# A change to a kernel

A Trainium2 kernel in raw Bass. Each change is traced through the code before it is run; then its result is given, and at the end why.

## The inputs

From the reference program:

~~~python
D_MODEL = 1024
BATCH = 1
SEQ = 512
DEPTH = 1
GLA_HEADS = 4
GLA_DK = 128
GLA_DV = 256
GLA_GATE_RANK = 16
GLA_TAU = 16.0
GLA_CHUNK = 64
NSA_HEADS = 8
NSA_GROUPS = 2
NSA_REP = NSA_HEADS // NSA_GROUPS
NSA_DH = 64
NSA_CMP_LEN = 32
NSA_CMP_STRIDE = 16
NSA_SLC_LEN = 64
NSA_N_SEL = 16
NSA_WINDOW = 512
NSA_Q_BLOCK = 128
D_FF = 2816
RMS_EPS = 1e-6
NEG = -1e30
GLA_QK_W = GLA_HEADS * GLA_DK
GLA_V_W = GLA_HEADS * GLA_DV
NSA_Q_W = NSA_HEADS * NSA_DH
NSA_KV_W = NSA_GROUPS * NSA_DH
NSA_GATE_W = NSA_HEADS * 3
IN_SPLITS = (GLA_QK_W, GLA_QK_W, GLA_V_W, GLA_V_W, GLA_GATE_RANK,
             NSA_Q_W, NSA_KV_W, NSA_KV_W, NSA_KV_W, NSA_KV_W, NSA_KV_W, NSA_KV_W,
             NSA_GATE_W, D_MODEL, D_MODEL)
IN_WIDTH = 4 * GLA_QK_W // 2 + 2 * GLA_V_W + GLA_GATE_RANK + NSA_Q_W + 6 * NSA_KV_W + NSA_GATE_W + 2 * D_MODEL
GRID_W = 64
D_MIX = D_MODEL
D_CONV = D_MIX // 2
D_ATTN = D_MIX - D_CONV
HEAD_DIM = 64
N_HEADS = D_ATTN // HEAD_DIM
CONV_WIDTH = 31
def setup_inputs(seed=0):
    out = dict(first_inputs(seed))
    for name, value in second_inputs(seed + 1).items():
        if name != "x":
            out[name + "_2"] = value
    return out
def setup_inputs(seed=0):
    import zlib
    import numpy as np
    out = dict(_drawn_inputs(seed))
    spreads = {}
    factors = {'nsa_cmp_pe_k': 8.0,
     'norm1_g_2': 8.0,
     'q_norm_g_2': 8.0,
     'k_norm_g_2': 8.0,
     'rpb_2': 8.0,
     'dw_bias_2': 20.001,
     'conv_ln_g_2': 29.197,
     'conv_ln_b_2': 31.276,
     'norm2_g_2': 5.865}
    for name, (base, spread) in spreads.items():
        noise = np.random.default_rng([zlib.crc32(name.encode()), seed]).standard_normal(out[name].shape)
        drawn = base * np.exp(spread * noise) if base else spread * noise
        out[name] = jnp.asarray(drawn.astype(out[name].dtype))
    for name, factor in factors.items():
        out[name] = (out[name] * factor).astype(out[name].dtype)
    return out
~~~

## The kernel

This version passes the check below. Parts that the changes do not touch are left out, as marked.

~~~python
from contextlib import ExitStack
import numpy as np
import concourse.bass as bass
from concourse import mybir
ALU = mybir.AluOpType
ACT = mybir.ActivationFunctionType
F32 = mybir.dt.float32
F32R = mybir.dt.float32r
I32 = mybir.dt.int32
AX = mybir.AxisListType
P = 128
S = 512
TT = S // P
D = 1024
KD = D // P
FF = 2816
KF = FF // P
# ... lines 18 to 27 left out
GW, GR, NAC = 64, 8, 16
# ... lines 29 to 38 left out
PHASES = [("in1", GRR, KD), ("r", KD, KD), ("mgn", 2 * KD, KD), ("pg", KD, KD), ("pn", KD, KD // 2),
          ("out1", KD, KD), ("gu1", 2 * KF, KD), ("dn1", KD, KF),
          ("in2", 20, KD), ("out2", KD, KD), ("gu2", 2 * KF, KD), ("dn2", KD, KF)]
CB = 8
CW = CB * P
FIRST, ROW = 16512, 512
NBANK = 4
class Phase:
    def __init__(self, name, nt, k, c0, t0, b0):
        self.name, self.nt, self.k, self.c0, self.t0, self.b0 = name, nt, k, c0, t0, b0
        if k == CB // 2:
            self.starts4 = [0, CB]
        else:
            self.starts4 = [n * k + j for n in range(4) for j in range(0, k, CB)]
# ... lines 53 to 55 left out
    def chunk_of(self, tile, k):
        if self.k == CB // 2:
            return tile // 2, (tile % 2) * self.k + k
        return tile * (self.nc4 // 4) + k // CB, k % CB
    def last_chunk(self, tile):
        return self.chunk_of(tile, self.k - 1)[0] + 1
# ... lines 62 to 68 left out
PH, NCHUNK, NTILE, NBLOCK = plan()
# ... lines 70 to 124 left out
def grid_bias(rpb):
    out = np.full((QC, GR, 3, NH, KC, GR), NEG, np.float32)
    for pat, i in enumerate((0, 1, 3)):
        for c in range(QC):
            col = QC * i + c
            first = min(max(col - NAC // 2, 0), GW - NAC)
            k0, b0 = first - KEY_BASE[i], first - col + NAC - 1
# ... lines 132 to 134 left out
def two_blocks_kernel(nc, A):
    with ExitStack() as ctx:
# ... lines 137 to 139 left out
        def sem(name):
            if name not in sems:
                sems[name] = ctx.enter_context(nc.semaphore(name))
            return sems[name]
# ... lines 144 to 148 left out
        xT = sb("xT", [P, KD, S])
        raw = sb("raw", [P, 2, CW])
        wH = sb("wH", [P, 2, CW], F32R)
        wL = sb("wL", [P, 2, CW], F32R)
# ... lines 153 to 207 left out
        with ExitStack() as ffn:
            fH = sb("fH", [P, KF, S], F32R, ffn)
            fL = sb("fL", [P, KF, S], F32R, ffn)
# ... lines 211 to 234 left out
        B = [ctx.enter_context(nc.psum_tensor(f"bank{i}", [P, S], F32)) for i in range(8)]
# ... lines 236 to 258 left out
        R_UNITS = (5, 3, 5, 3)
# ... lines 260 to 269 left out
        def in1_bank(t):
            return {4: 6, 5: 7, 6: 5, 7: 4}.get(t, t % NBANK)
        def gu1_bank(t):
            return {4: 6, 5: 7, 6: 5, 7: 4}.get(t, (PH["gu1"].t0 + t) % NBANK)
        block = ctx.enter_context(nc.Block())
        @block.sync
        def _(sp):
            def load(c_slot, c_wait, block0):
                if c_wait is not None:
                    sp.wait_ge(sem("w_lo"), c_wait)
                sp.dma_start(raw[:, c_slot, :], A["w"][:, bass.ds(block0 * P, CW)])\
                    .then_inc(sem(f"w_landed{c_slot}"), 16)
            def grid_bias(n):
                sp.dma_start(bmk[:, n // 2, (n % 2) * 4:(n % 2) * 4 + 4, :], A["bias"][:, n // 2, (n % 2) * 4:(n % 2) * 4 + 4, :])\
                    .then_inc(sem("bias_landed"), 16)
            for p in PH.values():
                n4 = p.nt // 4
                if p.c0 == 0:
                    def x_tile(kt):
                        sp.dma_start(xT[:, kt, :], A["x"][kt * P:(kt + 1) * P, :]).then_inc(sem(f"x_landed{kt}"), 16)
                    x_tile(0)
                    sp.dma_start(raw[:, 0, 0:HALF], A["w"][:, 0:HALF]).then_inc(sem("first_landed"), 16)
                    x_tile(1)
                    sp.dma_start(raw[:, 0, HALF:CW], A["w"][:, HALF:CW]).then_inc(sem("w_landed0"), 16)
                    load(1, None, p.starts4[1])
                    for kt in range(2, KD):
                        x_tile(kt)
                    sp.dma_start(ct[:, 0:2 * P], A["ct"][:, 0:2 * P]).then_inc(sem("ones_landed"), 16)
                    for j in range(2, 4):
                        load(j % 2, j - 1, p.starts4[j])
                if p.name == "in2":
                    for j in range(p.nt):
                        load((p.c0 + j) % 2, p.c0 + j - 1, p.b0 + j * CB)
                        if j == 3:
                            sp.wait_ge(sem("ffn1_done"), 1)
                            grid_bias(0)
                        if 3 <= j < 8:
                            grid_bias(j - 2)
                    continue
                with sp.Fori(1 if p.c0 == 0 else 0, n4) as it:
                    for j in range(p.nc4):
                        load((p.c0 + j) % 2, it * p.nc4 + (p.c0 + j - 1), it * p.blocks4 + (p.b0 + p.starts4[j]))
# ... lines 312 to 321 stand in the diff
                pool.wait_ge(sem("w_hi"), n)
                pool.tensor_tensor(wL[:, c_slot, :], raw[:, c_slot, :], wH[:, c_slot, :].bitcast(F32),
                                   ALU.subtract).then_inc(sem("w_lo"), 1)
            def lows(c0, c1):
                with pool.Fori(0, (c1 - c0) // 2) as it:
                    for j in range(2):
                        low((c0 + j) % 2, it * 2 + (c0 + j + 1))
                if (c1 - c0) % 2:
                    low((c1 - 1) % 2, c1)
            i2 = PH["in2"].c0
            m = PH["mgn"].c0 + 2
            pool.wait_ge(sem("first_hi"), 1)
            pool.tensor_tensor(wL[:, 0, 0:HALF], raw[:, 0, 0:HALF], wH[:, 0, 0:HALF].bitcast(F32), ALU.subtract)\
                .then_inc(sem("first_lo"), 1)
            pool.wait_ge(sem("w_hi"), 1)
            pool.tensor_tensor(wL[:, 0, HALF:CW], raw[:, 0, HALF:CW], wH[:, 0, HALF:CW].bitcast(F32), ALU.subtract)\
                .then_inc(sem("w_lo"), 1)
            low(1, 2)
            lows(2, m)
            links = 0
            def linked(ins):
                nonlocal links
                links += 1
                ins.then_inc(sem("pool_link"), 1)
                pool.wait_ge(sem("pool_link"), links)
            def head_root(h):
                pool.wait_ge(sem("gla_rs"), 2)
                rs, t = rs4[:, h, :], nx[:]
                linked(pool.tensor_tensor(t, rs, rs, ALU.mult))
                linked(pool.tensor_tensor(t, t, bT[:, h, :], ALU.mult))
                linked(pool.tensor_scalar(t, t, -0.25, 0.75, ALU.mult, ALU.add))
# ... lines 353 to 373 left out
            def add_taps(t, n):
                for u in range(t, t + n):
                    pool.wait_ge(sem("conv_mul"), u + 1)
                    pool.wait_ge(sem("conv_add"), u + 1)
                    pool.tensor_tensor(yT[:, 3, :], yT[:, 3, :], tmp[:, u % 2, :], ALU.add)\
# ... lines 379 to 383 left out
            lows(PH["out2"].c0 + 2, NCHUNK)
        @block.scalar
        def _(act):
            act.dma_start(pv[:], A["pv"]).then_inc(sem("pv_landed"), 16)
            act.preload_act_table_set("natural_log_exp_and_others")
            def high(c_slot, landed, used):
                act.wait_ge(sem(f"w_landed{c_slot}"), landed)
                if used is not None:
                    act.wait_ge(sem("chunk_done"), used)
                act.activation(wH[:, c_slot, :], raw[:, c_slot, :], ACT.Copy).then_inc(sem("w_hi"), 1)
            def ahead(p, j, it=0, last=False):
                if last and p.c0 + p.nc4 * (p.nt // 4 - 1) + j + 2 >= NCHUNK:
                    act.wait_ge(sem("chunk_done"), it * p.nc4 + (p.c0 + j + 1))
# ... lines 397 to 400 left out
                act.wait_ge(sem("chunk_done"), it * p.nc4 + (p.c0 + j + 1))
                act.activation(wH[:, s, :], raw[:, s, :], ACT.Copy).then_inc(sem("w_hi"), 1)
            def ahead_beside(p, j, it, per):
                s = (p.c0 + j) % 2
                act.wait_ge(sem(f"w_landed{s}"), it * (per * 8) + 16 * ((p.c0 + j) // 2 + 2))
                act.wait_ge(sem("chunk_done"), it * per + (p.c0 + j + 1))
                act.activation(wH[:, s, :], raw[:, s, :], ACT.Copy).then_inc(sem("w_hi"), 1)
            def gemm(p, evict=None, mid=None, sums=None):
                def body(it, tiles, base, last=False, mid=None):
                    q = 0
                    for t in range(tiles):
                        while q < p.last_chunk(t):
                            if sums is not None and q == p.last_chunk(t) - 1:
                                act.wait_ge(sem("chunk_done"), it * p.nc4 + (p.c0 + q + 1))
                                square(sums * KD + t, lambda: B[(p.t0 + t) % NBANK][:], it)
                            ahead(p, base * p.nc4 // 4 + q, it, last)
                            q += 1
                        if mid is not None and t < 2:
                            mid[t]()
                        if evict is not None:
                            evict(it, base + t)
                n4 = p.nt // 4
                if mid is not None:
                    body(0, 4, 0, mid=mid)
                    with act.Fori(1, n4) as it:
                        body(it, 4, 0)
                elif p.name == PHASES[-1][0]:
                    with act.Fori(0, n4 - 1) as it:
                        body(it, 4, 0)
                    body(n4 - 1, 4, 0, True)
                else:
                    with act.Fori(0, n4) as it:
                        body(it, 4, 0)
                if p.nt % 4:
                    body(0, p.nt % 4, n4 * 4)
# ... lines 436 to 446 left out
            def high_of_x(use, gain, ready=None, norm=None, beside=False, kts=range(KD)):
                for kt in kts:
                    if ready is not None:
                        act.wait_ge(sem(ready), kt + 1)
                    act.activation(aH[:, kt, :], xT[:, kt, :], ACT.Copy, scale=vec(gain, kt))\
                        .then_inc(sem(use + "_hi"), 1)
                    if beside:
                        square(norm * KD + kt, lambda: xT[:, kt, :])
                for kt in range(KD if norm is not None and not beside else 0):
                    square(norm * KD + kt, lambda: xT[:, kt, :])
            def load_constants(part):
                a, b = ((2 * P + (NCT - 2 * P) * (part + u) // 3) for u in range(2))
                act.dma_start(ct[:, a:b], A["ct"][:, a:b]).then_inc(sem("ct_landed"), 16)
            def load_compression():
                act.dma_start(wa2[:], A["wa2"]).then_inc(sem("small_landed"), 16)
                for name, dst in (("w2k", w2k), ("w2v", w2v)):
                    act.dma_start(dst[:], A[name]).then_inc(sem("small_landed"), 16)
            def high_of_first(kt):
                act.wait_ge(sem(f"x_landed{kt}"), 16)
                act.activation(aH[:, kt, :], xT[:, kt, :], ACT.Copy, scale=vec("g_mix_pre", kt)).then_inc(sem("h1_hi"), 1)
            def squares_of_x(a, b):
                for n in range(a, b):
                    if n >= 2:
                        act.wait_ge(sem("sq_used"), n - 1)
                    act.activation(B[6 + n % 2][:], xT[:, n, :], ACT.Square).then_inc(sem("sq_ready"), 1)
            act.wait_ge(sem("first_landed"), 16)
            act.activation(wH[:, 0, 0:HALF], raw[:, 0, 0:HALF], ACT.Copy).then_inc(sem("first_hi"), 1)
# ... lines 474 to 476 left out
            act.activation(wH[:, 0, HALF:CW], raw[:, 0, HALF:CW], ACT.Copy).then_inc(sem("w_hi"), 1)
# ... lines 478 to 495 left out
            rsqrt(1, B[4][:], D, (sem("sum_ready"), 1))
# ... lines 497 to 500 left out
            for j in range(4):
# ... lines 502 to 504 left out
                if j == 2:
                    act.dma_start(w1k[:], A["w1k"].rearrange("p (l o) -> p l o", o=DH)).then_inc(sem("small_landed"), 16)
                if j == 3:
                    act.dma_start(w1v[:], A["w1v"].rearrange("p (l o) -> p l o", o=DH)).then_inc(sem("small_landed"), 16)
# ... lines 509 to 537 left out
            act.wait_ge(sem("bank_free"), NBANK + PH["r"].t0)
# ... lines 539 to 570 left out
            def tanh_of_r(n):
                act.wait_ge(sem("bank_free"), NBANK + PH["mgn"].t0)
# ... lines 573 to 615 left out
            for kt in range(KD):
                if kt == OG_ROOM:
                    act.wait_ge(sem("chunk_done"), PH["mgn"].c0 + 2 * KD)
# ... lines 619 to 621 left out
            def gate(dst, tiles):
                act.wait_ge(sem("bank_free"), NBANK + PH["mgn"].t0 + tiles)
# ... lines 624 to 629 left out
            gemm(PH["pg"], mid=(lambda: gate(sg, KD), gate_and_split))
            def high_mix(it, t):
                act.wait_ge(sem("pn_mix"), it * 4 + (t + 1))
                act.activation(aH[:, bass.ds(it * 4 + t, 1), :], B[(PH["pn"].t0 + t) % NBANK][:].unsqueeze(1), ACT.Copy)\
                    .then_inc(sem("mix1_hi"), 1)
            gemm(PH["pn"], high_mix)
            act.preload_act_table_set("natural_log_exp_and_others")
            gemm(PH["out1"], sums=1)
            rsqrt(2, narrow(B[4]), D, (sem("sum_ready"), 2), root, narrow(B[5]))
# ... lines 639 to 643 left out
            for kt in range(KD):
                square(2 * KD + kt, lambda: xT[:, kt, :])
                if kt == 1:
                    ahead(PH["gu1"], 2)
            def swiglu(p, tag, norm, by_k=False):
# ... lines 649 to 651 left out
                def high_f(it, j):
                    act.wait_ge(sem(tag + "_f"), it * 2 + (j + 1))
                    act.activation(fH[:, bass.ds(it * 2 + j, 1), :], tmp[:, j, :].unsqueeze(1), ACT.Copy)\
# ... lines 655 to 687 left out
            swiglu(PH["gu1"], "ff1", (3, B[5][:], D, (sem("sum_ready"), 3), nr[:], B[4][:]), True)
            act.preload_act_table_set("natural_log_exp_and_others")
            gemm(PH["dn1"], sums=3)
            rsqrt(4, narrow(B[4]), D, (sem("sum_ready"), 4), root, narrow(B[5]))
# ... lines 692 to 694 left out
            def evicted(t):
                act.wait_ge(sem("bank_free"), NBANK + p.t0 + t + 1)
# ... lines 697 to 749 left out
            rsqrt(5, B[6][:], D, (sem("sum_ready"), 5), nr[:], B[5][:])
# ... lines 751 to 831 left out
            def square_and_high(t):
                square(n5 + 4 + t, lambda: xT[:, t, :], wait=(sem("bank_free"), NBANK + q.t0 + t + 1))
                if t == 4:
                    act.wait_ge(sem("out2_conv"), 1)
                act.activation(aH[:, (t + 4) % KD, :], xT[:, t, :], ACT.Copy, scale=vec("g_norm2", t)).then_inc(sem("h4_hi"), 1)
# ... lines 837 to 847 left out
            swiglu(PH["gu2"], "ff2", (7, B[4][:], D, (sem("sum_ready"), 8), nr[:], B[5][:]))
            gemm(PH["dn2"])
        @block.tensor
        def _(pe):
            def tile_products(p, it, base, tiles, H, L, first=None, mid=None, turn=0, after=None, order=None, alone=None, idle=False):
                for t in range(tiles):
                    if mid is not None and t == 2:
                        mid()
                    if not idle:
                        pe.wait_ge(sem("bank_free"), it * 4 + (p.t0 + base + t + 1))
                    bank = B[(p.t0 + base + t) % NBANK] if alone is None else alone
                    for k in range(p.k):
                        q, b = p.chunk_of(t, k)
                        q += base * p.nc4 // 4
                        s = (p.c0 + q) % 2
                        if b == 0:
                            pe.wait_ge(sem("w_lo"), it * p.nc4 + (p.c0 + q + 1))
                        if first is not None and t == 0:
                            name, base_ = first if isinstance(first, tuple) else (first, 0)
                            pe.wait_ge(sem(name), base_ + k + 1)
                        block_ = slice(b * P, (b + 1) * P) if order is None else slice(order[k] * P, (order[k] + 1) * P)
                        hi, lo = wH[:, s, block_], wL[:, s, block_]
                        ka = (k + turn) % p.k if order is None else order[k]
                        pe.matmul(bank[:], hi, H[:, ka, :], start=(k == 0), stop=False)
                        pe.matmul(bank[:], hi, L[:, ka, :], start=False, stop=False)
                        mm = pe.matmul(bank[:], lo, H[:, ka, :], start=False, stop=(k == p.k - 1))
                        if b == CB - 1 or k == p.k - 1 and p.k != CB // 2:
                            mm.then_inc(sem("chunk_done"), 1)
                        if after is not None and t == 0:
                            after(k)
            def gemm(p, H=aH, L=aL, first=None, mid=None, turn=0):
                n4 = p.nt // 4
                if first is not None:
                    tile_products(p, 0, 0, 4, H, L, first, mid, turn)
                with pe.Fori(0 if first is None else 1, n4) as it:
                    tile_products(p, it, 0, 4, H, L, turn=turn)
                if p.nt % 4:
                    tile_products(p, 0, n4 * 4, p.nt % 4, H, L)
            def beside(p, it, per, banks, units, ago):
                for u in units:
# ... lines 888 to 890 left out
                    if k == 0:
                        pe.wait_ge(sem("bank_free"), it * per + (NBANK + p.t0 + t - ago))
                        pe.wait_ge(sem("w_lo"), it * per + (p.c0 + t + 1))
                    hi, lo = wH[:, s, k * P:(k + 1) * P], wL[:, s, k * P:(k + 1) * P]
# ... lines 895 to 897 left out
                    if k == KD - 1:
                        mm.then_inc(sem("chunk_done"), 1)
# ... lines 900 to 926 left out
            def group(g, tiles=4, **kw):
                tile_products(p, 0, 4 * g, tiles, aH, aL, **kw)
            pe.wait_ge(sem("bank_free"), NBANK)
            for k in range(KD):
                s = k // 2 % 2
                blocks_ = [slice((k % 2 * 4 + t) * P, (k % 2 * 4 + t + 1) * P) for t in range(4)]
# ... lines 933 to 937 left out
                for t in range(4):
                    pe.matmul(B[t][:], wH[:, s, blocks_[t]], aH[:, k, :], start=(k == 0), stop=False)
                if k == 0:
                    pe.wait_ge(sem("first_lo"), 1)
                else:
                    pe.wait_ge(sem("w_lo"), k // 2 + 1)
                for t in range(4):
                    pe.matmul(B[t][:], wL[:, s, blocks_[t]], aH[:, k, :], start=False, stop=False)
                pe.wait_ge(sem("h1_lo"), k + 1)
                for t in range(4):
                    mm = pe.matmul(B[t][:], wH[:, s, blocks_[t]], aL[:, k, :], start=False, stop=(k == KD - 1))
                if k % 2:
                    mm.then_inc(sem("chunk_done"), 1)
# ... lines 951 to 953 left out
            for t in range(4, 8):
                if t == 7:
                    pe.wait_ge(sem("bank_free"), NBANK + 1)
                tile_products(p, 0, t, 1, aH, aL, alone=B[in1_bank(t)], idle=True)
            group(2)
            pe.wait_ge(sem("ct_landed"), 48)
            pe.wait_ge(sem("bank_free"), NBANK + p.t0 + 8)
# ... lines 961 to 967 left out
            for i, w1 in enumerate((w1k, w1v)):
                for l in range(CL):
                    for g in range(NG):
                        r = slice(g * DH, (g + 1) * DH)
# ... lines 972 to 984 left out
            for g in range(NG):
                r = slice(g * DH, (g + 1) * DH)
# ... lines 987 to 994 left out
            pe.wait_ge(sem("bank_free"), NBANK + PH["r"].t0)
            pe.wait_ge(sem("b_ready"), GH)
            pe.wait_ge(sem("attn_zero"), 1)
            with pe.Fori(0, GH) as h:
                at = [0]
                def gate_products():
                    n = R_UNITS[at[0]]
                    first = sum(R_UNITS[:at[0]])
                    beside(PH["r"], h, 2, (3,), range(first, first + n), 0)
# ... lines 1004 to 1016 left out
                for t in range(TT):
                    c = slice(t * P, (t + 1) * P)
# ... lines 1019 to 1023 left out
                for c in range(NCH - 1):
                    r = slice((c % 2) * CH, (c % 2) * CH + CH)
# ... lines 1026 to 1030 left out
                for e in range(2):
                    ec = slice(e * P, (e + 1) * P)
                    for t in range(TT):
                        pe.matmul(B[e][:, t * P:(t + 1) * P], vS[:, t, ec], attnT[:, t, :], start=True, stop=(t == 0),
                                  skip_group_check=True)
                        for c in (2 * t, 2 * t + 1):
                            if c:
                                cc = slice(c * CH, (c + 1) * CH)
# ... lines 1039 to 1047 left out
            rows = [slice(g * DH, (g + 1) * DH) for g in range(NG)]
# ... lines 1049 to 1104 left out
            pe.wait_ge(sem("bank_free"), NBANK + PH["mgn"].t0)
# ... lines 1106 to 1121 left out
            gemm(PH["pg"], first="og_lo")
            pe.wait_ge(sem("on_lo"), KD // 2)
            gemm(PH["pn"], onH, onL)
            gemm(PH["out1"], first=("bank_free", NBANK + PH["pn"].t0))
# ... lines 1126 to 1130 left out
            for k in range(KD):
                s = (p.c0 + k // 2) % 2
                if k % 2 == 0:
                    pe.wait_ge(sem("w_lo"), p.c0 + k // 2 + 1)
                blocks_ = [slice((k % 2 * 4 + t) * P, (k % 2 * 4 + t + 1) * P) for t in range(4)]
                pe.wait_ge(sem("h2_hi"), k + 1)
                for t in range(4):
                    if k == 0:
                        pe.wait_ge(sem("bank_free"), p.t0 + t + 1)
                    pe.matmul(B[gu1_bank(t)][:], wH[:, s, blocks_[t]], aH[:, k, :], start=(k == 0), stop=False)
                    pe.matmul(B[gu1_bank(t)][:], wL[:, s, blocks_[t]], aH[:, k, :], start=False, stop=False)
                pe.wait_ge(sem("h2_lo"), k + 1)
                for t in range(4):
                    mm = pe.matmul(B[gu1_bank(t)][:], wH[:, s, blocks_[t]], aL[:, k, :], start=False, stop=(k == KD - 1))
                if k % 2:
                    mm.then_inc(sem("chunk_done"), 1)
            for t in range(4, 8):
                if t == 6:
                    pe.wait_ge(sem("bank_free"), NBANK + p.t0 + 1)
                tile_products(p, 0, t, 1, aH, aL, alone=B[gu1_bank(t)], idle=True,
                              after=(lambda k: total(3 * KD, B[5]) if k == 6 else None) if t == 4 else None)
            with pe.Fori(2, p.nt // 4) as it:
                tile_products(p, it, 0, 4, aH, aL)
            gemm(PH["dn1"], fH, fL, first=("ff1_fL", 2))
# ... lines 1155 to 1163 left out
            def block_product(bank, s, b, H, L, start, stop):
                hi, lo = wH[:, s, b * P:(b + 1) * P], wL[:, s, b * P:(b + 1) * P]
# ... lines 1166 to 1190 left out
            def value_turns(pp, half):
                bank = B[6 if pp < 3 else 4]
                if half == 0:
                    pe.wait_ge(sem("bank_free"), NBANK + PH["in2"].t0 + IN2.index(("v", pp)) + 1)
# ... lines 1195 to 1205 left out
            heads = [slice(hf * DH, (hf + 1) * DH) for hf in range(2)]
# ... lines 1207 to 1243 left out
            bank0, bank1 = (B[(p.t0 + t) % NBANK] for t in range(2))
            s0, s1 = (p.c0 % 2, (p.c0 + 1) % 2)
            pe.wait_ge(sem("w_lo"), p.c0 + 1)
            pe.wait_ge(sem("bank_free"), p.t0 + 1)
            for k in range(KD):
                b = slice(k * P, (k + 1) * P)
                pe.wait_ge(sem("h3_hi"), k + 1)
                pe.matmul(bank0[:], wH[:, s0, b], aH[:, k, :], start=(k == 0), stop=False, skip_group_check=True)
                pe.matmul(bank0[:], wL[:, s0, b], aH[:, k, :], start=False, stop=False, skip_group_check=True)
                add_up(k)
            def low_products(ks):
                for k in ks:
                    pe.wait_ge(sem("h3_lo"), k + 1)
                    mm = pe.matmul(bank0[:], wH[:, s0, k * P:(k + 1) * P], aL[:, k, :], start=False, stop=(k == KD - 1), skip_group_check=True)
                return mm
            def high_products(k):
                b = slice(k * P, (k + 1) * P)
                pe.matmul(bank1[:], wH[:, s1, b], aH[:, k, :], start=(k == 0), stop=False, skip_group_check=True)
                pe.matmul(bank1[:], wL[:, s1, b], aH[:, k, :], start=False, stop=False, skip_group_check=True)
            pe.wait_ge(sem("w_lo"), p.c0 + 2)
            pe.wait_ge(sem("bank_free"), p.t0 + 2)
# ... lines 1265 to 1267 left out
            low_products(range(KD - 3, KD)).then_inc(sem("chunk_done"), 1)
            for k in range(KD):
                if k >= 2:
                    high_products(k)
                mm = pe.matmul(bank1[:], wH[:, s1, k * P:(k + 1) * P], aL[:, k, :], start=False, stop=(k == KD - 1), skip_group_check=True)
            mm.then_inc(sem("chunk_done"), 1)
            for t in range(2, NT2):
                if t >= 4:
                    pe.wait_ge(sem("bank_free"), NBANK + p.t0 + max(t - 1, 1))
                pe.wait_ge(sem("w_lo"), p.c0 + t + 1)
                for k in range(KD):
# ... lines 1279 to 1299 left out
                    mm = block_product(B[(p.t0 + t) % NBANK if t < 4 else t % 2], (p.c0 + t) % 2, k, aH[:, k, :], aL[:, k, :], k == 0, k == KD - 1)
                mm.then_inc(sem("chunk_done"), 1)
            p = PH["out2"]
            seen = set()
            for n, (t, k) in enumerate(OUT2):
# ... lines 1305 to 1322 left out
                if n % CB == 0:
                    pe.wait_ge(sem("w_lo"), p.c0 + n // CB + 1)
                if t not in seen:
                    if t == 0:
                        pe.wait_ge(sem("bank_free"), NBANK + p.t0 - 1)
# ... lines 1328 to 1332 left out
                    if t == 3:
                        pe.wait_ge(sem("bank_free"), NBANK + p.t0)
                    if t == 4:
                        pe.wait_ge(sem("na_max"), 32)
                    if t == 5:
                        pe.wait_ge(sem("conv_val"), 4)
                    if t == 6:
                        pe.wait_ge(sem("na_pTS"), 16)
                    if t == 7:
                        pe.wait_ge(sem("na_lo"), 4)
                if k < 4:
                    pe.wait_ge(sem("conv_lo"), k + 1)
                else:
                    pe.wait_ge(sem("na_lo"), k - 3)
                H, L = (aH[:, k, :], aL[:, k, :]) if k < 4 else (mH[:, k - 4, :], mL[:, k - 4, :])
                def product():
                    return block_product(B[OUT2_BANK[t]], (p.c0 + n // CB) % 2, n % CB, H, L, t not in seen, OUT2[n + 1:].count((t, k)) == 0 and
                                         all(o[0] != t for o in OUT2[n + 1:]))
                if b == 0 and slot in STEP_AT:
                    last = []
                    scores(STEP_AT[slot], lambda: last.append(product()))
                    mm = last[0]
                else:
                    mm = product()
                seen.add(t)
                if n % CB == CB - 1:
                    mm.then_inc(sem("chunk_done"), 1)
                elif n in OUT2_ALONE:
                    mm.then_inc(sem("out2_tile"), 1)
# ... lines 1362 to 1368 stand in the diff
            def link(ins):
                chain[0] += 1
                ins.then_inc(sem("dve_link"), 1)
                dve.wait_ge(sem("dve_link"), chain[0])
            dve.memset(tmp[:, 0, :], 0.0).then_inc(sem("zeros"), 1)
            dve.memset(nr[:, 0:1], 0.0).then_inc(sem("bank_free"), NBANK)
            for name, n in (("gla_head", 1), ("conv_add", 2), ("ff1_fL", 2), ("ff2_fL", 2)):
                dve.sem_inc(sem(name), n)
            def newton(n, guess=nr):
                r, x, t = nr[:], nx[:], nt_[:]
                dve.wait_ge(sem("nr_ready"), n)
                link(dve.tensor_tensor(t, guess[:], x, ALU.mult))
                link(dve.scalar_tensor_tensor(t, t, -0.5, guess[:], ALU.mult, ALU.mult))
                link(dve.scalar_tensor_tensor(r, t, 1.5, guess[:], ALU.add, ALU.mult))
            def clear_sum(n):
                if n:
                    dve.wait_ge(sem("sum_ready"), n)
                link(dve.memset(ssum[:], 0.0))
            def add_square(n, it=0):
                dve.wait_ge(sem("sq_ready"), it * 4 + (n + 1))
                dve.wait_ge(sem("sq_used"), it * 4 + n)
                dve.tensor_tensor(ssum[:], ssum[:], sq[:, n % 2, :], ALU.add).then_inc(sem("sq_used"), 1)
            def norm(n, bank, guess=nr):
                dve.wait_ge(sem("ln_ready"), n)
                link(dve.tensor_scalar(nx[:], bank[:], 1.0 / D, EPS, ALU.mult, ALU.add))
                newton(n, guess)
            def token_root(n, bank, width, guess=root):
                dve.wait_ge(sem("ln_ready"), n)
                link(dve.tensor_scalar(root_x, narrow(bank), 1.0 / width, EPS, ALU.mult, ALU.add))
# ... lines 1398 to 1400 left out
                dve.scalar_tensor_tensor(root, root_t, 1.5, guess, ALU.add, ALU.mult).then_inc(sem("root_ready"), 1)
            def low_of_x(use, gain, kt):
                dve.wait_ge(sem(use + "_hi"), kt + 1)
                dve.scalar_tensor_tensor(aL[:, kt, :], xT[:, kt, :], vec(gain, kt), aH[:, kt, :].bitcast(F32),
# ... lines 1405 to 1410 left out
            def evict(p, write, first=0, last=None):
                with dve.Fori(first, p.nt // 4 if last is None else last) as it:
                    for t in range(4):
                        dve.wait_ge(sem("chunk_done"), it * p.nc4 + (p.c0 + p.last_chunk(t)))
                        write(it, t, B[(p.t0 + t) % NBANK])
# ... lines 1416 to 1418 left out
                        .then_inc(sem("bank_free"), 1)
                return write
            def copy_and_square(p, dst, u):
# ... lines 1422 to 1424 left out
                        .then_inc(sem("bank_free"), 1)
                    add_square(u * KD + t, it)
                evict(p, write, 0, 1)
                for t in range(4, KD):
                    dve.wait_ge(sem("sq_ready"), u * KD + t + 1)
                    dve.tensor_copy(dst[:, t, :], B[(p.t0 + t) % NBANK][:]).then_inc(sem("bank_free"), 1)
# ... lines 1431 to 1433 left out
            def low_of_first(kt):
                dve.wait_ge(sem("h1_hi"), kt + 1)
                dve.scalar_tensor_tensor(aL[:, kt, :], xT[:, kt, :], vec("g_mix_pre", kt), aH[:, kt, :].bitcast(F32),
                                         ALU.mult, ALU.subtract).then_inc(sem("h1_lo"), 1)
            def add_first_squares(a, b):
                for n in range(a, b):
                    dve.wait_ge(sem("sq_ready"), n + 1)
                    dve.wait_ge(sem("sq_used"), n)
                    if n:
                        dve.tensor_tensor(ssum[:], ssum[:], B[6 + n % 2][:], ALU.add).then_inc(sem("sq_used"), 1)
# ... lines 1444 to 1456 left out
            def group(g, tiles=4):
                for t in range(4 * g, 4 * g + tiles):
                    dve.wait_ge(sem("chunk_done"), p.c0 + t + 1)
                    slot = t + IN1_FIRST if t < IN1_EARLY else t - IN1_EARLY
                    dve.tensor_tensor(pj[:, slot, :], B[(p.t0 + t) % NBANK][:], nr[:], ALU.mult)\
                        .then_inc(sem("bank_free"), 1)
            for t in range(8):
                dve.wait_ge(sem("chunk_done"), max(t + 1, 4))
                dve.tensor_tensor(pj[:, IN1_FIRST + t, :], B[in1_bank(t)][:], nr[:], ALU.mult).then_inc(sem("bank_free"), 1)
            dve.wait_ge(sem("bank_free"), NBANK + p.t0 + 8)
            for i, (tile, pe_name) in enumerate(((KCT, "pe_k"), (VCT, "pe_v"))):
                for a in range(CL // CST):
# ... lines 1469 to 1471 left out
                    dve.tensor_tensor(kin[i][:, a * CST:(a + 1) * CST, :], src, pos, ALU.add).then_inc(sem("kin_ready"), 1)
# ... lines 1473 to 1478 left out
            def log_gate(h):
                dve.wait_ge(sem("la_act"), 3 * h + 3)
                link(dve.tensor_scalar(bT[:, h, :], B[ALPHA_BANK[h]][:], vec("b_alpha", h), 0.0, ALU.add, ALU.min))
                link(dve.tensor_tensor(bT[:, h, :], bT[:, h, :], tmp[:, h % 2, :], ALU.subtract))
                dve.tensor_tensor_scan(bT[:, h, :], cst("reset"), bT[:, h, :], 0.0, ALU.mult, ALU.add)\
# ... lines 1484 to 1499 left out
            dve.wait_ge(sem("bank_free"), NBANK + PH["r"].t0)
            dve.wait_ge(sem("b_ready"), GH)
            dve.wait_ge(sem("attn_zero"), 1)
            def beside(p, it, per, t, bank, first):
                dve.wait_ge(sem("chunk_done"), it * per + (p.c0 + t + 1))
                dve.tensor_tensor(pj[:, bass.ds(it * per + (first + t), 1), :], bank[:].unsqueeze(1), nr[:].unsqueeze(1), ALU.mult)\
                    .then_inc(sem("bank_free"), 1)
            def gate_tile(h, t):
                beside(PH["r"], h, 2, t, B[3], GRR)
            with dve.Fori(0, GH) as h:
# ... lines 1510 to 1524 left out
                for c in range(NCH - 1):
# ... lines 1526 to 1529 left out
                    else:
                        dve.wait_ge(sem("gla_st"), h * (NCH - 1) + c)
                        dve.scalar_tensor_tensor(st[:, c, :], st[:, c - 1, :], dec[:, c:c + 1], u, ALU.mult, ALU.add)\
# ... lines 1533 to 1539 left out
                dve.tensor_scalar(bT[:, bass.ds(h, 1), :], B[4][:], 1.0 / DV, EPS, ALU.mult, ALU.add)\
# ... lines 1541 to 1546 left out
            def compressed(r):
                for g in range(NG):
# ... lines 1549 to 1551 left out
                    dve.tensor_tensor(scS[:, :, g, :], B[SBANK[g]][:, 0:TT * NCP].rearrange("p (i n) -> p i n", n=NCP),
                                      biasc[:, :, g, :], ALU.add).then_inc(sem("nsa_max"), 1)
# ... lines 1554 to 1558 left out
            def compressed_over_sums(r):
                dve.wait_ge(sem("cmp_exp"), r + 1)
                dve.tensor_reduce(csum[:], scS[:], AX.X, ALU.add).then_inc(sem("cmp_dve"), 1)
# ... lines 1562 to 1569 left out
            def masked_max(r, j):
# ... lines 1571 to 1574 left out
                for g in range(NG):
                    dve.wait_ge(sem("nsa_s"), (r * PER_R + j) * NG + g + 1)
                    dve.tensor_tensor_reduce(out=pS[:, k % 2, g, 0:n], in0=B[SBANK[g]][:, 0:n], in1=biasg[g][:, S - n:S],
                                             scale=-2.0 ** -r, scalar=3e38, op0=ALU.add, op1=ALU.min,
# ... lines 1579 to 1601 left out
            for s, (r, j) in enumerate(NSTEPS):
# ... lines 1603 to 1616 left out
                if (r, j) in SILU_AT:
                    n = SILU_AT[r, j]
                    dve.wait_ge(sem("r_tanh"), n + 1)
                    dve.scalar_tensor_tensor(pj[:, GRR + n, :], tmp[:, n % 2, :], 1.0, pj[:, GRR + n, :], ALU.add, ALU.mult)\
# ... lines 1621 to 1628 left out
                dve.tensor_tensor(s_, bank[:], s_, ALU.mult).then_inc(sem("bank_free"), 1)
# ... lines 1630 to 1636 left out
            def mix_bank(t):
                return B[(PH["pn"].t0 + t) % NBANK][:]
            def add_gated(t):
                p = PH["pn"]
                dve.wait_ge(sem("chunk_done"), p.c0 + t // 4 * p.nc4 + p.last_chunk(t % 4))
                dve.tensor_tensor(mix_bank(t), mix_bank(t), sgn[:, t, :], ALU.mult).then_inc(sem("pn_mul"), 1)
                dve.wait_ge(sem("pn_mul"), t + 1)
                dve.tensor_tensor(mix_bank(t), mix_bank(t), sg[:, t, :], ALU.add).then_inc(sem("pn_mix"), 1)
            def low_of_mix(t):
                dve.wait_ge(sem("mix1_hi"), t + 1)
                dve.tensor_tensor(aL[:, t, :], mix_bank(t), aH[:, t, :].bitcast(F32), ALU.subtract).then_inc(sem("bank_free"), 1)
# ... lines 1648 to 1654 left out
            def residual_and_low(src, gain, name, use, next_gain, spread, lows_last=False):
                dve.wait_ge(sem("root_spread"), spread)
                for kt in range(KD):
# ... lines 1658 to 1660 left out
                    dve.tensor_tensor(xT[:, kt, :], xT[:, kt, :], tmp[:, kt % 2, :], ALU.add).then_inc(sem(name), 1)
# ... lines 1662 to 1665 left out
            token_root(2, B[4], D, narrow(B[5]))
# ... lines 1667 to 1671 left out
            def swiglu_pair(p, tag, it, j, gate_bank, up_bank, gate_done, up_done):
                dve.wait_ge(sem("chunk_done"), it * 4 + (p.c0 + gate_done))
                dve.wait_ge(sem(tag + "_fL"), it * 2 + (j + 1))
                dve.tensor_tensor(sq[:, j, :], gate_bank[:], nr[:], ALU.mult).then_inc(sem("bank_free"), 1)
                dve.wait_ge(sem("bank_free"), it * 4 + (NBANK + p.t0 + 2 * j + 1))
                dve.sem_inc(sem(tag + "_gate"), 1)
                dve.wait_ge(sem("chunk_done"), it * 4 + (p.c0 + up_done))
                dve.tensor_tensor(tmp[:, j, :], up_bank[:], nr[:], ALU.mult).then_inc(sem("bank_free"), 1)
                dve.wait_ge(sem("bank_free"), it * 4 + (NBANK + p.t0 + 2 * j + 2))
# ... lines 1681 to 1683 left out
                dve.tensor_tensor(fL[:, bass.ds(it * 2 + j, 1), :], tmp[:, j, :].unsqueeze(1),
                                  fH[:, bass.ds(it * 2 + j, 1), :].bitcast(F32), ALU.subtract)\
                    .then_inc(sem(tag + "_fL"), 1)
            def swiglu(p, tag, first=0):
                with dve.Fori(first, p.nt // 4) as it:
                    for j in range(2):
                        swiglu_pair(p, tag, it, j, B[(p.t0 + 2 * j) % NBANK], B[(p.t0 + 2 * j + 1) % NBANK], 2 * j + 1, 2 * j + 2)
# ... lines 1691 to 1698 left out
            token_root(4, B[4], D, narrow(B[5]))
# ... lines 1700 to 1706 left out
            def out_of_psum(t):
                dve.wait_ge(sem("chunk_done"), p.c0 + t + 1)
                bank = B[(p.t0 + t) % NBANK if t < 4 else t % 2][:]
# ... lines 1710 to 1712 left out
                    dve.tensor_tensor(dst, bank, nr[:], ALU.mult).then_inc(sem("bank_free"), 1)
# ... lines 1714 to 1720 left out
                                  nrc[:].rearrange("p (c r) -> p c r", r=GR), ALU.mult).then_inc(sem("bank_free"), 1)
# ... lines 1722 to 1726 left out
            def taps(n):
                for _ in range(n):
# ... lines 1729 to 1731 left out
                    if u == 0:
# ... lines 1733 to 1735 left out
                        dve.tensor_scalar(B[7][:], up[:, c, 0:S], pv[:, w:w + 1], vec("dw_bias", c), ALU.mult, ALU.add)\
                            .then_inc(sem("conv_step"), 1)
                    else:
                        dve.wait_ge(sem("conv_step"), steps[0])
                        dve.scalar_tensor_tensor(B[7][:], up[:, c, u:u + S], pv[:, w + u:w + u + 1], B[7][:],
                                                 ALU.mult, ALU.add).then_inc(sem("conv_step"), 1)
                    steps[0] += 1
            def masked_max(s):
# ... lines 1744 to 1748 left out
                for hf in range(2):
# ... lines 1750 to 1752 left out
                    dve.tensor_tensor_reduce(out=p2[:, s % 3, hf, :], in0=src, in1=bmk[:, (0, 1, 1, 2)[i], 2 * pp + hf, :],
                                             scale=-1.0, scalar=3e38, op0=ALU.add, op1=ALU.min, accum_out=nm2[:, s, hf:hf + 1])\
# ... lines 1755 to 1763 left out
            def head_roots(pp):
                r, x, t = hroot, hroot_x, hroot_t
                dve.wait_ge(sem("qk_ln"), pp + 1)
                link(dve.tensor_scalar(x, B[6][:, 0:4 * TT], 1.0 / DH, EPS, ALU.mult, ALU.add))
# ... lines 1768 to 1770 left out
                dve.scalar_tensor_tensor(r, t, 1.5, r, ALU.add, ALU.mult).then_inc(sem("qk_root"), 1)
# ... lines 1772 to 1780 left out
            for t in range(1, NT2):
# ... lines 1782 to 1803 left out
                if t == 15:
                    dve.wait_ge(sem("conv_out"), 2)
                    dve.wait_ge(sem("sum_ready"), 4)
                    dve.tensor_tensor(ssum[:], yT[:, 0, :], yT[:, 1, :], ALU.add).then_inc(sem("ln_add"), 1)
# ... lines 1808 to 1810 left out
                if t == NT2 - 2:
                    dve.wait_ge(sem("conv_step"), 3 * TAPS)
                    dve.wait_ge(sem("ln_add"), 1)
                    dve.tensor_tensor(ssum[:], B[7][:], ssum[:], ALU.add).then_inc(sem("ln_add"), 1)
                    dve.wait_ge(sem("ln_add"), 2)
                    dve.wait_ge(sem("conv_add"), TAPS + 1)
                    dve.tensor_tensor(ssum[:], ssum[:], yT[:, 3, :], ALU.add).then_inc(sem("ln_add"), 1)
# ... lines 1818 to 1822 left out
            for j in range(4):
                dve.scalar_tensor_tensor(yT[:, j, :], B[7][:], -1.0 / S, yT[:, j, :], ALU.mult, ALU.add)\
# ... lines 1825 to 1827 left out
            dve.tensor_tensor(ssum[:], sq[:, 0, :], sq[:, 1, :], ALU.add).then_inc(sem("sq_used"), 2)
# ... lines 1829 to 1838 left out
            def scaled(j):
# ... lines 1840 to 1842 left out
                dve.tensor_scalar(yT[:, j, :], yT[:, j, :], vec("ln_b", j), None, ALU.add).then_inc(sem("conv_x"), 1)
            def silu_of_conv(j):
                dve.wait_ge(sem("conv_tanh"), j + 1)
                dve.scalar_tensor_tensor(yT[:, j, :], sq[:, j % 2, :], 1.0, yT[:, j, :], ALU.add, ALU.mult)\
# ... lines 1847 to 1880 left out
            over_sums(15)
            copied(15)
            low_out(3)
            p = PH["out2"]
            alone = list(OUT2_ALONE.values())
            def add_attended(t):
                if t in alone:
                    dve.wait_ge(sem("out2_tile"), alone.index(t) + 1)
                else:
                    dve.wait_ge(sem("chunk_done"), p.c0 + {3: 5, 5: 6, 6: 7, 7: 8}[t])
                dve.tensor_tensor(xT[:, t, :], B[OUT2_BANK[t]][:], xT[:, t, :], ALU.add).then_inc(sem("bank_free"), 1)
            def low_of_out(t):
                dve.wait_ge(sem("h4_hi"), t + 1)
                a = (t + 4) % KD
                dve.scalar_tensor_tensor(aL[:, a, :], xT[:, t, :], vec("g_norm2", t), aH[:, a, :].bitcast(F32),
                                         ALU.mult, ALU.subtract).then_inc(sem("h4_lo"), 1)
            for t in range(4):
                add_attended(t)
            for t in range(4):
                add_square(5 * KD + 4 + t)
                low_of_out(t)
            for t in range(4, KD - 1):
                add_attended(t)
            for t in range(4, KD - 1):
                add_square(5 * KD + 4 + t)
                low_of_out(t)
            add_attended(KD - 1)
            low_of_out(KD - 1)
            add_square(5 * KD + 4 + KD - 1)
# ... lines 1910 to 1918 stand in the diff
    def blocks(w):
        k, n = w.shape[0] // P, w.shape[1] // P
        return w.reshape(k, P, n, P).transpose(1, 2, 0, 3).reshape(P, -1)
    w = f["w_in"]
    z = np.zeros((D, P), np.float32)
    gw = 3 * NH
    at = np.cumsum([0, GH * DK, GH * DK, GH * DV, GH * DV, RANK, NH * DH] + 6 * [NG * DH] + [gw, D, D])
    sec = [w[:, at[i]:at[i + 1]] for i in range(len(at) - 1)]
    misc = np.concatenate([sec[4], z[:, :GATE_ROW - RANK], sec[12], z[:, :P - GATE_ROW - gw]], 1)
    nq = sec[5].reshape(D, NG, NR, DH).transpose(0, 2, 1, 3).reshape(D, NH * DH)
    k_c, v_c, k_s, v_s, k_w, v_w = sec[6:12]
    in1 = np.concatenate([sec[2], sec[0], sec[1], misc, k_c, v_c, v_s, v_w, k_s, k_w, nq], 1)
    in1 = np.concatenate([in1[:, IN1_FIRST * P:], in1[:, :IN1_FIRST * P], sec[3]], 1)
    pn = f["w_proj_nsa"].reshape(NG, NR, DH, D).transpose(1, 0, 2, 3).reshape(NH * DH, D)
    def pairs(g, u):
        return np.stack([g.reshape(D, KF, P), u.reshape(D, KF, P)], 2).reshape(D, 2 * FF)
    in2 = np.concatenate([f["w_in_2"][:, (IN2_COLUMN[a] + n) * P:(IN2_COLUMN[a] + n + 1) * P] for a, n in IN2], 1)
    out2 = blocks(f["w_out_2"]).reshape(P, KD, KD, P)
    out2 = np.stack([out2[:, t, k] for t, k in OUT2], 1).reshape(P, -1)
    gu1 = blocks(pairs(f["w_ffn_gate"], f["w_ffn_up"]))
    def first4(a):
        return np.concatenate([a[:, :4 * D].reshape(P, 4, KD, P).transpose(0, 2, 1, 3).reshape(P, 4 * D), a[:, 4 * D:]], 1)
    stream = np.concatenate(
        [first4(blocks(in1))] + [blocks(a) for a in (sec[13], sec[14], f["w_proj_gla"], pn, f["w_out"])] + [first4(gu1)]
        + [blocks(a) for a in (f["w_ffn_down"], in2)] + [out2] + [blocks(a) for a in (pairs(f["w_gate_2"], f["w_up_2"]), f["w_down_2"])]
        + [np.zeros((P, CW), np.float32)], 1)
    assert stream.shape[1] == NBLOCK * P + CW
    def cols(v):
        return v.reshape(-1, P).T
# ... lines 1948 to 1966 left out
def kernel(**inputs):
# ... lines 1968 to 1974 left out
    aps["out"] = nc.dram_tensor("out_x", (D, S), F32, kind="ExternalOutput").ap()
    two_blocks_kernel(nc, aps)
    r = run_bass_kernel_spmd(nc, [arrays], core_ids=[0])
    return np.asarray(r.results[0]["out_x"]).T.reshape(1, S, D)
~~~

## The check

Each version is built for the chip and then run in the instruction-level simulator with its race detector on. The run must end, and the outputs must be finite and agree with the reference within bounds. A version can fail by a data race, a semaphore race, a deadlock, NaN or inf, wrong values, a read of memory that it has not written, or a refusal by the build. The simulator fills memory that was never written with NaN and refuses most reads of bytes that still belong to an earlier tile.

## Change 1, to the kernel above

~~~diff
--- before.py
+++ after.py
@@ -312,10 +312,14 @@
                 for j in range(p.nt % 4):
                     c = n4 * 4 + j
                     load((p.c0 + c) % 2, p.c0 + c - 1, p.b0 + c * CB)
-            for kt in range(KD):
+            for kt in range(KD - 1):
                 sp.wait_ge(sem("bank_free"), NBANK + PH["dn2"].t0 + kt + 1)
                 sp.dma_start(A["out"][kt * P:(kt + 1) * P, :], xT[:, kt, :]).then_inc(sem("stored"), 16)
-            sp.wait_ge(sem("stored"), 16 * KD)
+            for h in range(2):
+                c = slice(h * S // 2, (h + 1) * S // 2)
+                sp.wait_ge(sem("half_added"), h + 1)
+                sp.dma_start(A["out"][D - P:D, c], xT[:, KD - 1, c]).then_inc(sem("stored"), 16)
+            sp.wait_ge(sem("stored"), 16 * (KD + 1))
         @block.gpsimd
         def _(pool):
             def low(c_slot, n):
@@ -1362,7 +1366,26 @@
                 elif (t, k) == (7, 3):
                     mm.then_inc(sem("out2_conv"), 1)
             gemm(PH["gu2"], first="h4_lo", mid=lambda: total(5 * KD + 4 + KD, B[4]), turn=4)
-            gemm(PH["dn2"], fH, fL, first=("ff2_fL", 2))
+            p = PH["dn2"]
+            tile_products(p, 0, 0, 4, fH, fL, first=("ff2_fL", 2))
+            for t in range(4, KD - 1):
+                tile_products(p, 0, t, 1, fH, fL)
+            t = KD - 1
+            halves = [(B[(p.t0 + t) % NBANK], slice(0, S // 2)), (B[4], slice(S // 2, S))]
+            pe.wait_ge(sem("bank_free"), p.t0 + t + 1)
+            for k in range(KF):
+                q, b = p.chunk_of(t, k)
+                s, blk = (p.c0 + q) % 2, slice(b * P, (b + 1) * P)
+                if b == 0:
+                    pe.wait_ge(sem("w_lo"), p.c0 + q + 1)
+                for bank, c in halves:
+                    pe.matmul(bank[:, c], wH[:, s, blk], fH[:, k, c], start=(k == 0), stop=False)
+                    pe.matmul(bank[:, c], wH[:, s, blk], fL[:, k, c], start=False, stop=False)
+                    mm = pe.matmul(bank[:, c], wL[:, s, blk], fH[:, k, c], start=False, stop=(k == KF - 1))
+                    if k == KF - 1 and c.start == 0:
+                        mm.then_inc(sem("half_done"), 1)
+                if b == CB - 1 or k == KF - 1:
+                    mm.then_inc(sem("chunk_done"), 1)
         @block.vector
         def _(dve):
             chain = [0]
@@ -1910,9 +1933,14 @@
             norm(7, B[4], B[5])
             swiglu(PH["gu2"], "ff2")
             p = PH["dn2"]
-            for t in range(KD):
+            for t in range(KD - 1):
                 dve.wait_ge(sem("chunk_done"), p.c0 + (t // 4) * p.nc4 + p.last_chunk(t % 4))
                 dve.tensor_tensor(xT[:, t, :], B[(p.t0 + t) % NBANK][:], xT[:, t, :], ALU.add).then_inc(sem("bank_free"), 1)
+            t = KD - 1
+            for h in range(2):
+                c = slice(h * S // 2, (h + 1) * S // 2)
+                dve.wait_ge(*((sem("half_done"), 1) if h == 0 else (sem("chunk_done"), NCHUNK)))
+                dve.tensor_tensor(xT[:, t, c], B[(p.t0 + t) % NBANK if h == 0 else 4][:, c], xT[:, t, c], ALU.add).then_inc(sem("half_added"), 1)
 def lay_out(inputs):
     f = {k: np.asarray(v) for k, v in inputs.items()}
     f = {k: (v[0] if k != "x" else v[0]) for k, v in f.items()}
~~~

### Trace

1. The diff, hunk by hunk.
   - Sync: seven whole-tile stores instead of eight. Two stores of `xT[:, 7, c]` wait on the new semaphore `half_added`, and the final wait on `stored` becomes `16 * (KD + 1)`.
   - Tensor: `gemm(PH["dn2"], ...)` becomes tiles 0-3, then tiles 4, 5 and 6 singly, then a written-out tile 7. Tile 7 is split by columns over `B[(p.t0+7)%NBANK]` (0:256) and `B[4]` (256:512), with the new semaphore `half_done`.
   - Vector: seven whole adds with `bank_free`. Tile 7 has two half adds gated by `half_done` and by `chunk_done` at `NCHUNK`, each incrementing `half_added`.

2. Phase numbers for `("dn2", KD, KF)`: nt = 8, k = 22. `starts4` has j = 0, 8, 16 for each of four tiles, so nc4 = 12, which is 3 chunks per tile. `last_chunk(0)` = 3. The phase is last in `PHASES` and has 24 chunks, so `NCHUNK` = p.c0 + 24. That agrees with the scalar test `p.c0 + p.nc4 * (p.nt // 4 - 1) + j + 2 >= NCHUNK`.

3. Do the single-tile calls keep the counts of the old `Fori(1, 2)`?
   - For `tile_products(p, 0, 4, 1, fH, fL)`, base = 4 and the inner t = 0. The `bank_free` wait is p.t0 + 5; the old one was 4 + (p.t0 + 0 + 1), the same.
   - The bank is `B[(p.t0+4)%4]`, the old B[p.t0%4].
   - `q += base * p.nc4 // 4` gives 12 + k//8. The `w_lo` waits are c0+13, 14, 15; the old ones were 12 + c0 + 1, 2, 3.
   - Slot parity is (c0+12+k//8)%2, and the old it*12 is even. Equal.
   - For base 6, q = 18, 19, 20, and `bank_free` is p.t0 + 7. `chunk_done` rises at k = 7, 15, 21, three per tile. The default `first=None` drops the `ff2_fL` wait, but tile 0 already waited up to 2 + 22 on this queue.

4. Tile 7 weights. `chunk_of(7, k)` = 21 + k//8, k%8. At k=0: q=21, b=0, wait `w_lo` c0+22. At k=8: q=22, wait c0+23. At k=16: q=23, wait c0+24 = NCHUNK. The third chunk ends at k=21, b=5. `chunk_done` rises at b=7 (k=7 and 15) and at k=21, so 21 + 3 = 24 in total. Does the increment release a slot while a half still reads it? It sits after the `for bank, c in halves` loop, on the last lo product of the second half. The Trainium skill (tensor engine page) states that MATMULs start and end in program order, so the first half's reads are over too. Scalar and Sync see the same counts as before.

5. Can one matmul receive two increments? At k=21 with c.start == 0, `half_done` goes on the first half's third product. `mm` is then rebound by the second half, and that one gets `chunk_done`. Distinct instructions.

6. Operands and accumulation.
   - `fH[:, k, c]` is [128, 256] F32R, the output is [128, 256] fp32 within one bank, and the weights are the same 128-column block. These are the engine's legal spaces.
   - Could a `start` in one half clear the other's bits? The Trainium skill on PSUM says a first matmul clears the written bits of the whole 2 KiB bank. The halves are in different banks, (p.t0+7)%4 in 0..3 against 4, so neither start touches the other's partial sum. Each bank gets one start at k=0 and one stop at k=21, with 66 products added.
   - Columns read later are exactly those written: 0:256 in the first bank and 256:512 in B[4].

7. Is the first bank free? `bank_free` starts at NBANK through the memset. The wait p.t0+8 = NBANK + p.t0 + 4 means dn2 tile 3 is evicted, and tile 3 was the last user of B[(p.t0+7)%4]. Closed by `pe.wait_ge(sem("bank_free"), p.t0 + t + 1)`.

8. Is B[4] free? This is a new use with no wait naming it.
   - Its printed last use is `total(5 * KD + 4 + KD, B[4])` in gu2, read by the scalar `swiglu(PH["gu2"], "ff2", (7, B[4][:], ...))` and by the vector `norm(7, B[4], B[5])`.
   - `norm` waits on `ln_ready` before it reads B[4], and its read goes through `link`, which waits for completion. `newton` then waits on `nr_ready`.
   - Only afterwards does the vector engine run `swiglu(PH["gu2"], "ff2")`, whose `ff2_fL` increments the PE needs in dn2 tile 0: `first=("ff2_fL", 2)` reaches 24, all 22 pairs.
   - The scalar body of `swiglu` is partly left out. Work feeding `fH` is ahead of `ff2_fL` as well, since `fL` is formed from `fH`. The dn2 scalar gemm has neither `evict` nor `sums`, so it touches no bank.
   - B[4] is therefore quiet by tile 7, four to seven tiles after that chain.

9. Reads by the vector engine. With h=0 it waits for `half_done` ≥ 1, set on completion of the last write to the first bank. It may then read columns 0:256 while the PE is still writing B[4]. The skill's collision rule needs the same bank and quadrant, and these banks differ. After the `half_done` matmul the PE writes only B[4]. With h=1 it waits for `chunk_done` ≥ NCHUNK, carried by the last product into B[4]. Could another increment meet that count? Only the PE raises `chunk_done`, in order, and the 24th of dn2 is that product.

10. Are the new vector operands legal? `B[...][:, c]` is the single PSUM input, fp32, and `xT[:, t, c]` is SBUF input and output in place at equal addresses. Index expression for h=0: `(p.t0 + t) % NBANK if h == 0 else 4`, inside the brackets, matching the PE. The old content of `xT[:, 7, :]` came from `add_attended(KD - 1)`, whose `bank_free` increment and the long chain since are complete. The scalar reads of that row were consumed through `h4_hi` and the squares. The two half adds touch disjoint columns and need no order between them.

11. Sync stores. kt=0..6 wait for NBANK + p.t0 + 1..7, and the vector loop gives exactly seven dn2 increments. Does anything printed still wait for the eighth? The PE's greatest is p.t0+8 = NBANK + p.t0 + 4, and Sync's is NBANK + p.t0 + 7. No starvation. Slices: `h * S // 2` gives 0 and 256, the ends 256 and 512. `A["out"][D - P:D, c]` is rows 896:1024, the same as kt=7. Each half store waits for its own add: the first may run while the vector engine writes columns 256:512, which are other bytes. `half_added` rises only on one in-order queue. Stores: 7 + 2 = 9, and 16 * (KD + 1) = 144, equal.

12. Cycles? The first half add needs only PE products, whose waits are `w_lo` up to NCHUNK and tile 3's eviction. `w_lo` NCHUNK needs the last load and a slot released by chunk c0+22's `chunk_done`, which is raised at k=7 of tile 7, before the k=16 wait. No circular wait. Rebinding `p` in the tensor block follows the gu2 call, and `tile_products` takes `p` as its parameter, so nothing traced there changes. Two more semaphores are needed; the total cannot be formed from the printed lines.

13. Weighing. Counts, banks, slices and stores all agree. The riskiest access is the unannounced PE write to `B[4]`, closed by `norm(7, B[4], B[5])` preceding every `ff2_fL` increment of `swiglu(PH["gu2"], "ff2")` on the vector queue and by the PE's `first=("ff2_fL", 2)`. The next is the half add beside running matmuls, closed by separate banks and `half_done`. The remaining doubt is in left-out lines only. The forecast is that the version passes.

Verdict before the run: it passes the check (chance of passing: 93 in 100).

### Result

The version passed the check. It also gave the right result on a Trainium2 chip.

## Why change 1 passed

A near version deadlocked:

~~~text
DeadlockException: Deadlock detected!
simulate(): machine quiescent with 5 timeline(s) still parked — deadlock:
  The program has branches, so an instruction said to be still to come may never run.
  Core 0: ACT is stuck at I-10464 (UnconditionalBranch, just after kernel.py:406): chunk_done (Sem132) is 234 and must be >= 235. Everything found on this core that adds to it has run; PE I-8404 (Matmult, kernel.py:1384) is the last in program order.
  Core 0: SP is stuck at I-10474 (EventSemaphore, just after kernel.py:321): barrier_Pool_Activation_PE_DVE_SP_release (Sem97) is 0 and must be >= 1. PL I-10477 (EventSemaphore) would add 4, but comes 1 instruction after I-10476, where PL is stuck.
[cut]
~~~

From that version to this one:

~~~diff
--- before.py
+++ after.py
@@ -1383,7 +1383,7 @@
                     pe.matmul(bank[:, c], wH[:, s, blk], fL[:, k, c], start=False, stop=False)
                     mm = pe.matmul(bank[:, c], wL[:, s, blk], fH[:, k, c], start=False, stop=(k == KF - 1))
-                    if k == KF - 1:
+                    if k == KF - 1 and c.start == 0:
                         mm.then_inc(sem("half_done"), 1)
-                if b == CB - 1:
+                if b == CB - 1 or k == KF - 1:
                     mm.then_inc(sem("chunk_done"), 1)
         @block.vector
@@ -1940,5 +1940,5 @@
             for h in range(2):
                 c = slice(h * S // 2, (h + 1) * S // 2)
-                dve.wait_ge(sem("half_done"), h + 1)
+                dve.wait_ge(*((sem("half_done"), 1) if h == 0 else (sem("chunk_done"), NCHUNK)))
                 dve.tensor_tensor(xT[:, t, c], B[(p.t0 + t) % NBANK if h == 0 else 4][:, c], xT[:, t, c], ALU.add).then_inc(sem("half_added"), 1)
 def lay_out(inputs):
~~~

The weak place is the count on `chunk_done` in the written-out tile 7. It has 22 blocks in chunks of 8, 8 and 6, so its last chunk ends at k = 21 with b = 5, not at `CB - 1`. The line `if b == CB - 1 or k == KF - 1:` gives the third increment, bringing dn2 to 24 and the total to `NCHUNK`. The rule comes from the code: each chunk, full or short, must raise `chunk_done` once, since the scalar branch for the last chunks in `ahead` waits for the last two counts, `NCHUNK - 1` and `NCHUNK`.

The near version tested only `b == CB - 1`, so tile 7 gave two increments. Its message says `chunk_done` "is 234 and must be >= 235", that everything adding to it has run, and that ACT is stuck; the stop at SP's barrier likely follows from that. 235 is then likely `NCHUNK`. There the vector engine waited on `half_done` up to 2 and did not need the missing count.

Here the last product of k = 21 carries `chunk_done`, and `c.start == 0` leaves `half_done` to the first half's product alone. The second half add waits for `chunk_done` at `NCHUNK`, so its bank `B[4]` is complete. The starts clear written bits in two different banks, as the PSUM page requires.

The trace in hindsight. The forecast was right. Step 4 decided it: increments at k=7, k=15 and k=21 make 21 + 3 = 24, the count the near version missed by one; step 2 names the scalar test tied to `NCHUNK`. Step 12 looked for a cycle only through `w_lo` and did not follow the scalar's last wait, though step 4's count satisfies it. Step 8 rested partly on left-out scalar lines of `swiglu` and `rsqrt` for the freedom of `B[4]`; the simulator run found no race there and the chip run gave the right result. Step 12's semaphore total, left open, is settled by the build.

To carry over. When a tile's product loop is written out by hand, recount each increment on the shared chunk semaphore through the final short chunk, and compare the total with the largest wait on every engine, including waits that guard no data of the new code.
